# A change to a kernel

A Trainium2 kernel in raw Bass. Each change is traced through the code before it is run; then its result is given, and at the end why.

## The inputs

From the reference program:

~~~python
D_MODEL = 1024
BATCH = 1
SEQ = 256
DEPTH = 1
DEC_BATCH = 8
DEC_SEQ = 1
PAST_LEN = 256
PAGE_SIZE = 128
HEAD_DIM = 64
NSA_HEADS = 8
NSA_KV_HEADS = 2
NSA_GROUP = NSA_HEADS // NSA_KV_HEADS
CMP_BLOCK = 32
CMP_STRIDE = 16
CMP_HIDDEN = 256
SEL_BLOCK = 64
N_SEL = 8
WINDOW = 512
NSA_Q_BLOCK = 64
MOBA_HEADS = 8
MOBA_BLOCK = 256
MOBA_TOPK = 3
MOBA_Q_BLOCK = 32
N_EXPERTS = 32
TOP_K = 4
D_FF = D_MODEL
SWIGLU_LIMIT = 7.0
SWIGLU_ALPHA = 1.702
MOE_BLOCK = 128
ROPE_THETA = 10000.0
EPS = 1e-6
NEG = -1e30
POS_BIG = 1e30
kernel_name = 'nsa_moba_gated_hybrid_moe_step'
~~~

The reference program's inputs, by name, type and shape:

~~~text
x_prompt: float32 [1, 256, 1024]
x_sample: float32 [8, 1, 1024]
cache_nsa_cmp_k: float32 [20, 128, 2, 64]
cache_nsa_cmp_v: float32 [20, 128, 2, 64]
cache_nsa_sel_k: float32 [20, 128, 2, 64]
cache_nsa_sel_v: float32 [20, 128, 2, 64]
cache_nsa_win_k: float32 [8, 256, 2, 64]
cache_nsa_win_v: float32 [8, 256, 2, 64]
cache_moba_k: float32 [20, 128, 8, 64]
cache_moba_v: float32 [20, 128, 8, 64]
page_table: int32 [8, 2]
norm_attn: float32 [1024]
w_in: float32 [1024, 4888]
g_qa: float32 [64]
g_ka: float32 [3, 64]
g_kc: float32 [64]
cmp_pos_k: float32 [32, 64]
cmp_w1_k: float32 [2048, 256]
cmp_w2_k: float32 [256, 64]
cmp_pos_v: float32 [32, 64]
cmp_w1_v: float32 [2048, 256]
cmp_w2_v: float32 [256, 64]
g_qb: float32 [64]
g_kb: float32 [64]
w_up_a: float32 [512, 1024]
w_up_b: float32 [512, 1024]
w_out: float32 [1024, 1024]
norm_ffn: float32 [1024]
w_router: float32 [1024, 32]
b_router: float32 [32]
w_gu: float32 [32, 1024, 2048]
b_gu: float32 [32, 2048]
w_down: float32 [32, 1024, 1024]
b_down: float32 [32, 1024]
~~~

## The kernel

This version passes the check below. Parts that the changes do not touch are left out, as marked.

~~~python
from contextlib import ExitStack
import numpy as np
import concourse.bass as bass
from concourse import mybir
F32 = mybir.dt.float32
I32 = mybir.dt.int32
BF16 = mybir.dt.bfloat16
U32 = mybir.dt.uint32
ALU = mybir.AluOpType
ACT = mybir.ActivationFunctionType
X = mybir.AxisListType.X
P = 128
# ... lines 13 to 43 left out
def constants():
# ... lines 45 to 96 left out
    packed = np.concatenate([np.asarray(a, np.float32).reshape(P, -1) for a in parts.values()], 1)
    return at, np.ascontiguousarray(packed, dtype=np.float32)
def build(nc, t, const_at, const_w):
    ctx = ExitStack()
    with ctx:
        total = 53200
        arena = ctx.enter_context(nc.sbuf_tensor("arena", [P, total], F32))
        banks = ctx.enter_context(nc.psum_tensor("banks", [P, 8, 512], F32))
        def sem(name):
            return ctx.enter_context(nc.semaphore(name))
        dve_chain, chained = sem("dve_chain"), [0]
# ... lines 108 to 212 left out
            eng.dma_start(dst, src).then_inc(stored[group], 16)
            store_count[group] += 16
        head_gain, gain = at(out_at, 7, HD), at(out_at + 448, D)
        xdT = at(out_at + 1472, KC, 32)
        x = at(k_at, NT, D)
        square_out = at(d_at + 4608, D)
        eps, sumsq, rstd = small[:, 8:9], small[:, 0:3], small[:, 4:7]
        x_in, gain_in, n_root, n_scaled, n_turned = [sem(f"n_x{i}") for i in range(NT)], sem("n_gain"), sem("n_root"), sem("n_scaled"), sem("n_turned")
        n_sq, n_kept, n_clear, n_gains = sem("n_sq"), [sem(f"n_kept{i}") for i in range(NT)], sem("n_clear"), sem("n_gains")
        proj_done, tile_out, dec_out, ss_done = sem("proj_done"), sem("p_tile_out"), sem("p_dec_out"), sem("p_ss")
        root_done, rope_done, v_copied = sem("p_root"), sem("p_rope"), sem("p_vcopied")
        p_turned, p_copied = sem("p_turned"), sem("p_copied")
        cache_in = sem("cache_in")
        ROW = 2 * 512 + P
        raw = [at(blk_at + ROW * i, ROW) for i in range(4)]
        squares, xcos, xsin = [at(k_at + ROW * i, ROW) for i in range(2)], at(k_at + 2 * ROW, ROW), at(k_at + 3 * ROW, ROW)
        head_ss = [at(k_at + 4 * ROW + 18 * i, 18) for i in range(2)]
        def tiles(row, w=512):
            return row[:, 0:1024].rearrange("p (t c) -> p t c", t=2)[:, :, 0:w]
        def decoded(row):
            return row[:, 1024:ROW]
        K_CMP, K_WIN, Q_A, Q_B, K_B, V_B = range(6)
        segs = {K_CMP: [(0, 1, slice(0, 32)), (256, 2, slice(64, 96))], K_WIN: [(0, 3, slice(0, 32))]}
        whole_gain = {Q_A: 0, Q_B: 4, K_B: 5}
# ... lines 237 to 243 stand in the diff
            stored[n], store_count[n] = sem(f"stored_{n}"), 0
        cmp_rows = [at(d_at + 2304 * i, 9, NSA_G, 2 * HD) for i in range(2)]
        c_turned, c_out = sem("c_turned"), [sem("c_copied_act"), sem("c_copied_dve")]
        hid_done, h_chain, bent, h_ready = sem("hid_done"), sem("h_chain"), sem("bent"), sem("h_ready")
        packed_done, rows_out, c_ms, c_root, c_normed = sem("packed_done"), sem("rows_out"), sem("c_ms"), sem("c_root"), sem("c_normed")
        c_final, c_kept, c_zero, small_in, prompt_in = sem("c_final"), sem("c_kept"), sem("c_zero"), sem("small_in"), sem("prompt_in")
        rT = [at(k_at + 2432 * i, 19, P) for i in range(2)]
        vcZ, vc_rows = at(k_at + 4096, 4, P), at(k_at + 4608, 2, P)
        pre, cube, bend = ([at(d_at + 1080 * a + 270 * i, 270) for i in range(4)] for a in range(3))
        hidden = [at(d_at + 3240 + 540 * i, 2, NSA_G, 9 * NC) for i in range(2)]
        kc_rows = at(d_at + 4320, 2, P)
        w2 = [at(d_at + 4608 + 128 * i, 2, HD) for i in range(2)]
        pos_rows = [at(d_at + 4864 + P * i, P) for i in range(2)]
# ... lines 257 to 262 stand in the diff
        q_nsa, q_cmp, q_moba = at(blk_at, 576), at(blk_at + 576, 64), at(blk_at + 640, 4, 272)
        p_nsa, p_moba, p_cmp = at(blk_at + 1728, 257), at(blk_at + 1988, 257), at(blk_at + 2248, 120)
        pT_nsa, pT_new, pT_moba = at(blk_at + 2368, 2, 152), at(blk_at + 2672, 152), at(blk_at + 2824, 2, 88)
        pT_mnew, pT_cmp = at(blk_at + 3000, 88), at(blk_at + 3088, 88)
        own_new = at(blk_at + 3176, 2, 8)
        soft = at(blk_at + 3192, 24)
        o_nsa, o_moba = at(blk_at + 3216, 2, P), at(blk_at + 3472, 2, 512)
        sig_nsa = g_nsa
        kT = [at(k_at + 1536 * i, 1536) for i in range(2)]
        q_spread, k_turned, k_out, qk_done = sem("q_spread"), sem("k_turned"), [sem("k_out_act"), sem("k_out_dve")], sem("qk_done")
        gate_e, gate_done, gate_rows, d_min, d_exp = (sem("d_" + x) for x in ("ge", "gd", "gr", "min", "exp"))
        d_prob, d_turned, d_kept, pv_done, o_out, o_turned, o_kept = (sem("d_" + x) for x in ("prob", "turned", "kept", "pv", "oout", "oturned", "okept"))
        units = [("moba", j, 0) for j in range(4)] + [("nsa", j, i) for j in range(4) for i in range(2)]
        UNITS = len(units)
        def blocks_of(unit):
            kind, j, i = unit
            if kind == "moba":
                return [(0, kbT[:, j, :], P, 0), (1, kbT[:, j, :], 2 * P, P)]
            n = P * (i + 1)
            return [(i, ksT, n, 0), (i, kwT, n, n)]
        def out_job(unit):
            return unit[1] if unit[0] == "moba" else 4 + unit[1]
        def closes(unit):
            return unit[0] == "moba" or unit[2] == 1
# ... lines 287 to 301 left out
        def load_expert_slot(eng, e, s, to=None):
            to = s if to is None else to
# ... lines 304 to 323 left out
        def prompt_rows(sp):
            sp.wait_ge(stored[K_CMP], 32 * len(stores[K_CMP]))
# ... lines 326 to 367 left out
        def compress_pool(pool):
# ... lines 369 to 373 left out
            for n in (K_CMP, K_WIN, K_B):
                pool.wait_ge(stored[n], store_count[n])
            nc.gpsimd.memset(at(blk_at, 1728), 0.0).then_inc(q_spread, 1)
            nc.gpsimd.memset(at(blk_at + 2368, 808), 0.0).then_inc(q_spread, 1)
            nc.gpsimd.memset(q_own, 0.0).then_inc(q_spread, 1)
            pool.wait_ge(c_turned, 20)
            nc.gpsimd.memset(kc_rows, 0.0).then_inc(c_zero, 1)
            pool.wait_ge(c_final, 2)
            nc.gpsimd.memset(cmp_p, 0.0).then_inc(cmp_exp, 1)
            pool.wait_ge(pv_done, 2)
            nc.gpsimd.memset(xn2[:, 2, :], 0.0).then_inc(r_clear, 1)
            nc.gpsimd.memset(logits, 0.0).then_inc(r_clear, 1)
            nc.gpsimd.memset(top8, 0.0).then_inc(r_clear, 1)
            nc.gpsimd.memset(chosen, 0.0).then_inc(r_clear, 1)
            pool.wait_ge(bias_in, 16 * 6)
            for step, less in enumerate(("less_first", "less_second", None)):
                nc.gpsimd.tensor_copy(bias_parts[0:SPLIT, :], bias[0:SPLIT, :]).then_inc(bias_split, 1)
                if less:
                    pool.wait_ge(bias_left, step + 1)
            pool.wait_ge(up_done, 16)
            nc.gpsimd.memset(acc, 0.0).then_inc(S["added"], 1)
        def copy_rows(eng, copy, e):
            eng.wait_ge(rope_done, 5)
            for job in range(e, 20, 2):
                eng.wait_ge(c_turned, job + 1)
                if job < 2:
                    eng.wait_ge(c_zero, 2)
# ... lines 401 to 407 stand in the diff
            for job in jobs:
                b, k = divmod(job, 3)
                eng.wait_ge(k_turned, job + 1)
                if b >= 2:
                    eng.wait_ge(qk_done, b - 1)
                copy(kT[b % 2][:, 512 * k:512 * k + 512], banks[:, job % 4, :]).then_inc(k_out[job % 2], 1)
        def compress_pe(pe):
            pe.wait_ge(small_in, 64)
            pe.wait_ge(cache_in, 16 * 64)
            pe.wait_ge(tile_out, 22)
            for job in range(20):
                if job >= 4:
                    pe.wait_ge(c_out[job % 2], job // 2 - 1)
# ... lines 421 to 428 stand in the diff
                mm.then_inc(c_turned, 1)
            pe.wait_ge(dec_out, 17)
            pe.wait_ge(p_copied, 11)
            for i in range(2):
# ... lines 433 to 445 stand in the diff
            if b % 2 == 0:
                pe.wait_ge(ring_in[n % RING], landed[n])
            for k in range(3):
                job = 3 * b + k
                if job >= 4:
                    pe.wait_ge(k_out[job % 2], job // 2 - 1)
                for i in range(4):
                    c = [P * i, 512 + 512 * (i % 2) + P * (i // 2), 512 + 512 * (i % 2) + P * (2 + i // 2)][k]
                    mm = nc.tensor.transpose(banks[:, job % 4, P * i:P * i + P], rows[:, c:c + P], ident)
                mm.then_inc(k_turned, 1)
        def cached_scores(pe, b):
            for e in range(2):
                pe.wait_ge(k_out[e], (3 * b + 3 + 1 - e) // 2)
            keys = kT[b % 2]
            for br in range(2):
                nc.tensor.matmul(banks[64 * br:64 * br + 64, S_NSA, 0:256], q_nsa[:, 64 * b:64 * b + 64], keys[:, 256 * br:256 * br + 256],
                                 start=(b == 0), stop=(b == DB - 1), skip_group_check=True)
            for j in range(4):
                mm = nc.tensor.matmul(banks[32 * j:32 * j + 32, S_MOBA, 0:256], q_moba[:, j, 32 * b:32 * b + 32], keys[:, 512 + 256 * j:768 + 256 * j],
                                      start=(b == 0), stop=(b == DB - 1), skip_group_check=True, tile_position=(0, 32 * j))
            mm.then_inc(qk_done, 1)
        def own_scores(pe):
            for br in range(2):
                nc.tensor.matmul(banks[64 * br:64 * br + 64, 7, 256:256 + DB], q_cmp, (ksT, kwT)[br][:, SEQ:TOK], start=True, stop=True)
            for j in range(4):
                mm = nc.tensor.matmul(banks[32 * j:32 * j + 32, 7, 264:264 + DB], q_own[:, j, :], kbT[:, j, SEQ:TOK], start=True, stop=True, tile_position=(0, 32 * j))
            mm.then_inc(own_done, 1)
        def packed(pe, i):
            pe.wait_ge(h_ready, 4 * (i + 1))
            for part, rows, s0 in pieces:
                n = rows // NC
                for g in range(NSA_G):
                    for m in range(2):
                        mm = nc.tensor.matmul(banks[0:rows, 6 + i, P * part + HD * g:P * part + HD * g + HD],
                                              hidden[i][:, m, g, NC * s0:NC * (s0 + n)], w2[i][:, m, :], start=(m == 0), stop=(m == 1))
            mm.then_inc(packed_done, 1)
        def gate_tile(pe, f):
            if f % 4 == 0:
                pe.wait_ge(ring_in[(GATES + f // 4) % RING], landed[GATES + f // 4])
            if f >= 1:
                pe.wait_ge(g_sig, f)
            w = slot(GATES + f // 4, KC)
            for c in range(KC):
# ... lines 489 to 497 stand in the diff
            turn_keys(pe, 2)
            pe.wait_ge(rows_out, 4)
            own_scores(pe)
            for j in range(4):
                mm = nc.tensor.matmul(banks[:, 6, P * j:P * j + P], const("spread")[0:NC, j, :], vc_rows[0:NC, 0, :], start=True, stop=True)
            mm.then_inc(c_final, 1)
            cached_scores(pe, 1)
            pe.wait_ge(own_summed, 2)
            for i in range(2):
                nc.tensor.matmul(banks[:, S_NSA + i, 256:257], ident, soft[:, 16 + i:17 + i], start=False, stop=True, skip_group_check=True)
            turn_keys(pe, 3)
            cached_scores(pe, 2)
            turn_keys(pe, 4)
            pe.wait_ge(c_normed, 1)
            for part, rows, _ in pieces:
                mm = nc.tensor.transpose(banks[:, 7, NC * part:NC * part + rows], kc_rows[0:rows, part, :], ident[0:rows, 0:rows])
            mm.then_inc(c_final, 1)
            for b in range(3, DB):
                cached_scores(pe, b)
                if b + 2 < DB:
                    turn_keys(pe, b + 2)
            pe.wait_ge(c_kept, 2)
            nc.tensor.matmul(banks[0:64, S_CMP, 0:120], q_cmp, kcT[:, NC:NC + 120], start=True, stop=True)
# ... lines 521 to 612 left out
            for half in range(2):
# ... lines 614 to 626 left out
                for term in range(7):
                    for b in batches:
                        row, w = 32 * (b % 4), 8 * b
                        br, k = divmod(term, 3)
# ... lines 631 to 639 left out
            pe.wait_ge(o_out, 3)
            for n in range(2):
                nc.tensor.transpose(banks[:, 0, P * n:P * n + P], o_nsa[:, n, :], ident)
            for n in range(2):
                for j in range(4):
                    mm = nc.tensor.transpose(banks[:, 1 + n, P * j:P * j + P], o_moba[:, n, P * j:P * j + P], ident)
            mm.then_inc(o_turned, 1)
            gate_tile(pe, 15)
        def merge_pe(pe):
            pe.wait_ge(o_kept, 3)
            pe.wait_ge(g_sig, 16)
            for m in range(KC):
                for x, (o, n) in enumerate(((oaT, UP_A), (obT, UP_B))):
                    if m == 0:
                        pe.wait_ge(ring_in[n % RING], landed[n])
                    if m >= 2:
                        pe.wait_ge(up_scaled, 2 * (m - 2) + x + 1)
                    w = slot(n, 4)
                    for j in range(4):
                        mm = nc.tensor.matmul(banks[:, 4 + 2 * (m % 2) + x, 0:TOK], w[:, j, P * m:P * m + P], o[:, j, :], start=(j == 0), stop=(j == 3))
                    mm.then_inc(up_done, 1)
            route_pe(pe)
        def compress_act(act):
            copy_rows(act, nc.scalar.copy, 0)
# ... lines 664 to 669 stand in the diff
            eng.wait_ge(a_turned, 2 * u + x + 1)
            if u >= 2:
                eng.wait_ge(a_pv, u - 1)
# ... lines 673 to 679 stand in the diff
            copy_keys(act, nc.scalar.copy, (14,))
            act.wait_ge(c_final, 2)
            nc.scalar.copy(kcT, banks[:, 7, 0:NC + 120]).then_inc(c_kept, 1)
            copy_keys(act, nc.scalar.copy, range(16, 24, 2))
            for i, (dst, src, rows) in enumerate(((p_nsa, banks[:, S_NSA, 0:257], P), (p_moba, banks[:, S_MOBA, 0:257], P), (p_cmp[0:64, :], p_cmp[0:64, :], 64))):
                act.wait_ge(d_min, i + 1)
                nc.scalar.activation(dst, src, ACT.Exp, scale=-1.0, bias=soft[0:rows, i:i + 1], accum_out=soft[0:rows, 4 + i:5 + i]).then_inc(d_exp, 1)
            act.wait_ge(cmp_exp, 2)
            flat = cmp_s.rearrange("p a b c -> p (a b c)")
            nc.scalar.activation(flat, flat, ACT.Exp, scale=-1.0).then_inc(cmp_exp, 1)
            def gate(f):
                act.wait_ge(g_done, f + 1)
                nc.scalar.activation(sig[:, f, :], banks[:, B_GATE, 0:TOK], ACT.Tanh, scale=0.5).then_inc(g_sig, 1)
            for u in range(UNITS + 1):
                done = 0
                if u < UNITS:
                    for x in range(2):
                        for k, (i, _, n, c) in enumerate(blocks_of(units[u])):
                            act.wait_ge(a_min, 4 * u + 2 * x + k + 1)
                            p = prob[u % 2][x][:, c:c + n]
                            nc.scalar.activation(p, p, ACT.Exp, scale=-1.0, bias=mins[u % 2][:, 2 * x + k:2 * x + k + 1],
                                                 accum_out=sums[u % 2][:, 2 * x + k:2 * x + k + 1]).then_inc(a_exp, 1)
                            if x == 0 and k == 0 and u >= 1:
                                keep(act, nc.scalar.copy, 0, u - 1)
# ... lines 704 to 725 left out
                    src = banks[half, 1:3, P * j + 2 * j + x:P * j + 2 * j + x + 97:32]
                    last = nc.scalar.copy(obT[half, j, SEQ:TOK].rearrange("p (n b) -> p n b", n=2), src)
            last.then_inc(o_kept, 1)
            gate(15)
        def compress_dve(dve):
            copy_rows(dve, nc.vector.tensor_copy, 1)
            dve.wait_ge(q_spread, 3)
            dve.wait_ge(p_copied, 11)
            for g in range(2):
                half = slice(64 * g, 64 * g + 64)
                src = qaT[half, :, SEQ:TOK].rearrange("p j b -> p b j")
                nc.vector.tensor_copy(q_nsa[half, :].rearrange("p (b x) -> p b x", x=72)[:, :, 4 * g:4 * g + 4], src)
                nc.vector.tensor_copy(q_cmp[half, :].rearrange("p (b x) -> p b x", x=8)[:, :, 4 * g:4 * g + 4], src)
                nc.vector.tensor_copy(q_moba[half].rearrange("p j (b x) -> p j b x", x=34)[:, :, :, g], qbT[half, :, SEQ:TOK])
                last = nc.vector.tensor_copy(q_own[half, :, 0:16].rearrange("p j (b x) -> p j b x", x=2)[:, :, :, g], qbT[half, :, SEQ:TOK])
            last.then_inc(q_spread, 1)
            dve.wait_ge(gate_e, 1)
            flat = sig_nsa.rearrange("p a b -> p (a b)")
            settle(nc.vector.tensor_scalar(flat, flat, 1.0, None, ALU.add))
            nc.vector.reciprocal(flat, flat).then_inc(gate_done, 1)
            for k in range(4):
                dve.wait_ge(hid_done, k + 1)
                bank = banks[:, 4 + k, :]
                settle(nc.vector.tensor_scalar(pre[k], bank[:, 0:270], bank[:, 270:271], None, ALU.add))
# ... lines 750 to 763 stand in the diff
                for part, rows, _ in pieces:
                    nc.vector.tensor_scalar(dst[0:rows, part, :], banks[0:rows, 6 + i, P * part:P * part + P], 0.5, None, ALU.mult).then_inc(rows_out, 1)
            dve.wait_ge(rows_out, 4)
            x = kc_rows.rearrange("p a (g d) -> p (a g) d", d=HD)
            sq = kc_sq.rearrange("p (a d) -> p a d", d=HD)
            settle(nc.vector.tensor_tensor(sq, x, x, ALU.mult))
            settle(nc.vector.tensor_reduce(kc_ss, sq, X, ALU.add))
            nc.vector.tensor_scalar(kc_ss, kc_ss, 1.0 / HD, EPS, ALU.mult, ALU.add).then_inc(c_ms, 1)
            dve.wait_ge(own_done, 1)
            for i in range(2):
                nc.vector.tensor_tensor_reduce(own_new[:, i, :], banks[:, 7, 256 + DB * i:256 + DB * i + DB], const(("own_nsa", "own_moba")[i]), 1.0, 0.0,
                                               ALU.mult, ALU.add, soft[:, 16 + i:17 + i]).then_inc(own_summed, 1)
            copy_keys(dve, nc.vector.tensor_copy, (7,))
            dve.wait_ge(c_root, 1)
            settle(nc.vector.reciprocal(kc_ss, kc_ss))
            settle(nc.vector.tensor_tensor(x, x, kc_ss.unsqueeze(2).broadcast_to([P, 4, HD]), ALU.mult))
            nc.vector.tensor_tensor(x, x, head_gain[:, 6, :].unsqueeze(1).broadcast_to([P, 4, HD]), ALU.mult).then_inc(c_normed, 1)
            dve.wait_ge(c_final, 1)
            nc.vector.tensor_copy(vcZ.rearrange("p a b -> p (a b)"), banks[:, 6, :]).then_inc(c_kept, 1)
            copy_keys(dve, nc.vector.tensor_copy, range(9, 24, 2))
            dve.wait_ge(qk_done, DB)
            for i in range(2):
                nc.vector.tensor_reduce(soft[:, i:i + 1], banks[:, S_NSA + i, 0:257], X, ALU.min).then_inc(d_min, 1)
            dve.wait_ge(gate_rows, 1)
# ... lines 788 to 938 left out
        S = {n: sem("e_" + n) for n in names}
# ... lines 940 to 1000 left out
        def gate_up(pe, q, place, half, scattered=None, between=None, where=None):
# ... lines 1002 to 1008 left out
            for c in range(KC):
                part = c // 2
                to, nth = where(part) if where is not None else (part, place)
# ... lines 1012 to 1021 left out
                if scattered is not None and c == 1:
                    pe.wait_ge(S["atkept"], q)
                    scatter(pe, scattered, q - 1)
                if between is not None:
                    between(c)
# ... lines 1027 to 1068 left out
        def down(pe, q, place, half, picks=pick, product=aT, where=None):
            unless_first(pe, S["ykept"], 2 * q)
            pe.wait_ge(S["atkept"], q + 1)
            for part in range(2):
# ... lines 1073 to 1076 left out
                to, nth = where(part) if where is not None else (4 + part, place)
# ... lines 1078 to 1109 left out
        def keep_out(act, q, half, scattered, items=None):
            act.wait_ge(S["ydone"], q + 1)
            if scattered is not None:
                unless_first(act, S["scat"], 4 * scattered)
            if items is not None:
# ... lines 1115 to 1134 left out
        def select_by_slot(dve, pair, slot_number, items=None):
            dve.wait_ge(S["spread"], pair + 1)
            if items is None:
# ... lines 1138 to 1169 left out
        def route_pe(pe):
# ... lines 1171 to 1173 left out
            def out_half(i, n, between=None):
                for c in range(KC):
                    mm = nc.tensor.matmul(banks[:, 2 * i + n, :], sig[:, c, P * i:P * i + P], slot((OUT_A, OUT_B)[c // 4], 4)[:, c % 4, 512 * n:512 * n + 512],
                                          start=(c == 0), stop=(c == KC - 1))
                    if between is not None and c == KC // 2 - 1:
                        between()
                mm.then_inc(out_done, 1)
            def turn_h(i, chunks, bank, done, turn):
# ... lines 1182 to 1219 left out
        def route_act(act):
            def keep_turned(i, chunks, bank, turn):
                r = ROWS[i]
                act.wait_ge(h_turned, turn)
# ... lines 1224 to 1373 left out
        def experts_pe(pe):
            def step(q, place, before, half, spread_pair=None, scattered=None):
                gate_up(pe, q, place, half, scattered)
                if scattered is not None:
                    pe.wait_ge(S["added"], 4 * scattered + 5)
                if spread_pair is not None:
# ... lines 1380 to 1382 left out
                if spread_pair is not None:
# ... lines 1384 to 1389 left out
                    nc.tensor.matmul(banks[:, 7, 0:1], const("before"), over[:, 1:2], start=True, stop=True).then_inc(l_found, 1)
                if c == 3:
                    pe.wait_ge(l_wanted, 2)
                    nc.tensor.matmul(banks[:, 7, 1:2], const("before"), over[:, 3:4], start=True, stop=True)
# ... lines 1394 to 1555 left out
        def experts_dve(dve):
# ... lines 1557 to 1581 left out
            def step(q, half, slots=None, scattered=None):
                dve.wait_ge(S["gathered"], q + 1)
                select(ranks(q + 1))
                if scattered is not None:
                    add(dve, scattered)
                clip_product(dve, q)
                if slots is not None:
# ... lines 1589 to 1708 left out
        with nc.Block() as block:
            @block.sync
            def _(sp):
# ... lines 1712 to 1733 left out
                def keep_kv(n):
                    sp.wait_ge(rope_done, n + 1)
                    for name, c, j in stores[n]:
                        p_out, s_out = t["p_" + name], t["s_" + name]
                        store(sp, p_out.rearrange("a (t p) h d -> p (a t) (h d)", p=P), tiles(raw[n])[:, :, c:c + KVA], n)
                        dst = s_out.rearrange("a b h d -> (a b) (h d)") if n == K_CMP else s_out[:, SEQ, :, :].rearrange("a h d -> a (h d)")
                        store(sp, dst, decoded(raw[n])[32 * j:32 * j + DB, :], n)
                cached(range(0, 4))
                for n in range(6):
                    sp.wait_ge(proj_done, 3 * (n + 1))
                    load_item(sp, n + RING)
                    if n == 1:
                        keep_kv(K_CMP)
                        cached(range(4, DB))
                    if n == 2:
                        keep_kv(K_WIN)
                        prompt_rows(sp)
                sp.wait_ge(rope_done, 5)
                store(sp, t["p_k_b"].rearrange("a (t p) h d -> p (a t) (h d)", p=P), tiles(raw[0]), K_B)
                for j in range(4):
                    store(sp, t["s_k_b"].rearrange("a b h d -> (a b) (h d)")[:, P * j:P * j + P], decoded(raw[0])[32 * j:32 * j + DB, :], K_B)
                sp.wait_ge(tile_out, 4 * 5 + 2)
                sp.wait_ge(dec_out, 2 * 5 + 7)
                store(sp, t["p_v_b"].rearrange("a (t p) h d -> p (a t) (h d)", p=P), v_moba[:, 0:2, :], V_B)
                store(sp, t["s_v_b"].rearrange("a b h d -> (a b) (h d)"), v_moba[0:DB, 2, :], V_B)
                dense_loads(sp)
                experts_sp(sp)
            @block.tensor
            def _(pe):
                pe.wait_ge(const_in, 16)
                for i in range(NT):
                    r = ROWS[i]
                    pe.wait_ge(n_scaled, i + 1)
                    for c in range(KC):
                        out = banks[:, 2 * i + c // 4, P * (c % 4):P * (c % 4) + P] if i < 2 else banks[:, 6, DB * c:DB * c + DB]
# ... lines 1769 to 1775 stand in the diff
                        return weights[:, c, :].rearrange("p (g j d) -> p j g d", g=NSA_G, j=GRP) if n == Q_A else weights[:, c, :]
                    for i in range(2):
                        if n == 0:
                            pe.wait_ge(n_kept[i], 2)
                        if i == 0:
                            pe.wait_ge(ring_in[n % RING], landed[n])
                        if n >= 2:
                            pe.wait_ge(tile_out, 4 * (n - 2) + 2 * i + 2)
                        out = banks[:, 2 * (n % 2) + i, 0:w]
                        if n == Q_A:
                            out = out.rearrange("p (j g d) -> p j g d", g=NSA_G, j=GRP)
# ... lines 1787 to 1792 stand in the diff
                        pe.wait_ge(dec_out, 2 * (n - 1) + [0, 0, 1, 3, 3, 3][n])
                    for c in range(KC):
                        for j in range(4):
                            q = min(w - P * j, P)
                            if q <= 0:
                                continue
                            out, part = banks[32 * j:32 * j + 32, 4 + n % 2, 0:q], weights[:, c, P * j:P * j + q]
                            if n == Q_A:
                                out, part = out.rearrange("p (g d) -> p g d", g=NSA_G), columns(c)[:, j]
                            mm = nc.tensor.matmul(out, xdT[:, c, :], part, start=(c == 0), stop=(c == KC - 1), tile_position=(0, 32 * j))
                    mm.then_inc(proj_done, 1)
                def turn(n):
                    pe.wait_ge(rope_done, n + 1)
                    row = raw[n % 4]
                    for k in range(jobs_of[n]):
                        job = jobs_before[n] + k
                        if job >= 2:
                            pe.wait_ge(p_copied, job - 1)
                        bank = banks[:, 6 + job % 2, :]
                        if n in (K_CMP, K_WIN):
                            c0 = 256 if n == K_CMP else 0
                            for i in range(2):
                                nc.tensor.transpose(bank[:, P * i:P * i + P], tiles(row)[:, i, c0:c0 + P], ident)
                            mm = nc.tensor.transpose(bank[:, 256:384], decoded(row), ident)
                        elif k < 2:
                            for j in range(2):
                                for i in range(2):
                                    c0 = P * (2 * k + j)
                                    mm = nc.tensor.transpose(bank[:, 256 * j + P * i:256 * j + P * i + P], tiles(row)[:, i, c0:c0 + P], ident)
# ... lines 1822 to 1831 stand in the diff
                experts_pe(pe)
            @block.scalar
            def _(act):
                for i in range(NT):
                    r = ROWS[i]
                    act.wait_ge(x_in[i], 16)
                    nc.scalar.activation(square_out[0:r, :], x[0:r, i, :], ACT.Square, accum_out=sumsq[0:r, i:i + 1]).then_inc(n_sq, 1)
                    act.wait_ge(n_sq, i + 1)
                    if i == 0:
                        act.wait_ge(n_clear, 1)
                    nc.scalar.activation(rstd[0:r, i:i + 1], sumsq[0:r, i:i + 1], ACT.Sqrt, scale=1.0 / D, bias=eps[0:r, :]).then_inc(n_root, 1)
# ... lines 1843 to 1849 stand in the diff
                        act.wait_ge(v_copied, 1)
                        act.wait_ge(stored[K_CMP], 32 * len(stores[K_CMP]))
                    if n < V_B and n >= 2:
                        act.wait_ge(ss_done, n - 1)
                    for i in range(2):
                        act.wait_ge(proj_done, 3 * n + i + 1)
                        src = banks[:, 2 * (n % 2) + i, 0:w]
                        if n == V_B:
                            nc.scalar.copy(v_moba[:, i, :], src).then_inc(tile_out, 1)
# ... lines 1859 to 1864 stand in the diff
                        rows = 64 if n == K_WIN else P
                        if n == 0:
                            act.wait_ge(n_clear, 5)
                        nc.scalar.copy(decoded(raw[n % 4])[0:rows, :], bank[0:rows, 0:P]).then_inc(dec_out, 1)
                        nc.scalar.activation(decoded(squares[n % 2])[0:rows, :], bank[0:rows, 0:P], ACT.Square).then_inc(dec_out, 1)
                    if n == K_CMP:
                        nc.scalar.copy(v_sel[0:DB, 2, :], bank[96:96 + DB, 0:P]).then_inc(dec_out, 1)
                    if n == K_WIN:
                        nc.scalar.copy(v_win[0:DB, 2, :], bank[32:32 + DB, 0:P]).then_inc(dec_out, 1)
                        nc.scalar.copy(g_nsa[0:DB, 2, :], bank[64:64 + DB, 0:24]).then_inc(dec_out, 1)
                    if n == V_B:
                        for j in range(4):
                            nc.scalar.copy(v_moba[0:DB, 2, P * j:P * j + P], bank[32 * j:32 * j + DB, 0:P]).then_inc(dec_out, 1)
                def roots(n):
                    act.wait_ge(ss_done, n + 1)
                    nc.scalar.activation(head_ss[n % 2], head_ss[n % 2], ACT.Sqrt, scale=1.0 / HD, bias=eps).then_inc(root_done, 1)
                def copies(n):
                    for k in range(jobs_of[n]):
                        job = jobs_before[n] + k
                        act.wait_ge(p_turned, job + 1)
                        bank = banks[:, 6 + job % 2, :]
                        if n in (K_CMP, K_WIN):
                            dst, j = (ksT, 2) if n == K_CMP else (kwT, 0)
                            nc.scalar.copy(dst[:, 0:SEQ], bank[:, 0:SEQ])
                            nc.scalar.copy(dst[:, SEQ:TOK], bank[:, 256 + 32 * j:256 + 32 * j + DB]).then_inc(p_copied, 1)
                        elif k < 2:
# ... lines 1891 to 1902 stand in the diff
                experts_act(act)
            @block.gpsimd
            def _(pool):
                nc.gpsimd.memset(eps, EPS).then_inc(n_clear, 1)
                nc.gpsimd.memset(xdT, 0.0).then_inc(n_clear, 1)
                nc.gpsimd.memset(g_nsa, 0.0).then_inc(n_clear, 1)
                nc.gpsimd.memset(decoded(raw[K_WIN]), 0.0).then_inc(n_clear, 1)
                nc.gpsimd.memset(head_ss[K_WIN], 1.0).then_inc(n_clear, 1)
                pool.wait_ge(n_clear, 5)
                pool.wait_ge(tile_out, 4)
                nc.gpsimd.tensor_copy(v_sel[:, 0:2, :], tiles(raw[K_CMP])[:, :, 384:512]).then_inc(v_copied, 1)
                pool.wait_ge(tile_out, 8)
                nc.gpsimd.tensor_copy(v_win[:, 0:2, :], tiles(raw[K_WIN])[:, :, 128:256]).then_inc(v_copied, 1)
                nc.gpsimd.tensor_copy(g_nsa[:, 0:2, :], tiles(raw[K_WIN])[:, :, 256:280]).then_inc(v_copied, 1)
                compress_pool(pool)
            @block.vector
            def _(dve):
                for i in range(NT):
                    r = ROWS[i]
                    dve.wait_ge(n_root, i + 1)
                    settle(nc.vector.reciprocal(rstd[0:r, i:i + 1], rstd[0:r, i:i + 1]))
                    if i == 0:
                        dve.wait_ge(gain_in, 16)
                    nc.vector.scalar_tensor_tensor(x[0:r, i, :], x[0:r, i, :], rstd[0:r, i:i + 1], gain[0:r, :], ALU.mult, ALU.mult).then_inc(n_scaled, 1)
# ... lines 1927 to 1944 left out
                for n in range(5):
# ... lines 1946 to 1948 left out
                    if n == K_WIN:
# ... lines 1950 to 1990 left out
                attend_dve(dve)
# ... lines 1992 to 2003 left out
def kernel(**inputs):
    import concourse.bacc as _bacc
    from concourse.bass_utils import run_bass_kernel_spmd as _run
    const_at, packed = constants()
    nc = _bacc.Bacc("TRN2", target_bir_lowering=False, num_devices=1)
    arrays, t = {"const": packed}, {}
# ... lines 2010 to 2015 left out
    build(nc, t, const_at, packed.shape[1])
    r = _run(nc, [arrays], core_ids=[0])
    return tuple(r.results[0][name] for name, _ in _OUTPUTS)
~~~

## The check

Each version is built for the chip and then run in the instruction-level simulator with its race detector on. The run must end, and the outputs must be finite and agree with the reference within bounds. A version can fail by a data race, a semaphore race, a deadlock, NaN or inf, wrong values, a read of memory that it has not written, or a refusal by the build. The simulator fills memory that was never written with NaN and refuses most reads of bytes that still belong to an earlier tile.

## Change 1, to the kernel above

~~~diff
--- before.py
+++ after.py
@@ -237,7 +237,7 @@
         dec_copies = {K_CMP: 1, K_WIN: 2, V_B: 4}
         jobs_of = {K_CMP: 1, K_WIN: 1, Q_A: 3, Q_B: 3, K_B: 3}
         jobs_before = [0, 1, 2, 5, 8]
-        turned_in = {2: [K_CMP, K_WIN], 3: [Q_A], 4: [Q_B], 5: [K_B]}
+        turned_in = {2: [K_CMP, K_WIN], 3: [Q_A], 4: [Q_B]}
         turned_to = {Q_A: qaT, Q_B: qbT, K_B: kbT}
         stores = {K_CMP: [("k_c", 0, 0), ("v_c", 128, 1), ("k_s", 256, 2), ("v_s", 384, 3)], K_WIN: [("k_w", 0, 0), ("v_w", 128, 1)]}
         for n in (K_CMP, K_WIN, K_B, V_B):
@@ -257,6 +257,7 @@
         kc_sq, kc_ss = at(d_at + 5120, 2 * P), at(d_at + 5376, 4)
         q_own = at(d_at + 5384, 4, 32)
         own_done, own_summed = sem("own_done"), sem("own_summed")
+        cmp_jobs = [(0, q) for q in range(1, 9)] + [(1, q) for q in range(1, 4)] + [(0, 0)] + [(1, q) for q in range(4, 9)] + [(1, 0)]
         pieces = [(0, NC, 0), (1, 120, 9 - 8)]
         GELU_C = float(np.sqrt(2.0 / np.pi))
         oaT, obT = at(out_at, 4, TOK), at(out_at + 4 * TOK, 4, TOK)
@@ -401,7 +402,7 @@
                     pairs = rT[job][:, 18, :].rearrange("p (r c) -> p c r", c=CST_R)
                     copy(pairs[:, 0:2, :], banks[:, job % 4, 0:CST_R].rearrange("p (c r) -> p c r", r=8)).then_inc(c_out[e], 1)
                 else:
-                    i, q = divmod(job - 2, 9)
+                    i, q = cmp_jobs[job - 2]
                     pairs = rT[i][:, 2 * q:2 * q + 2, :].rearrange("p a (r c) -> p a c r", c=CST_R)
                     copy(pairs, banks[:, job % 4, 0:2 * P].rearrange("p (a c r) -> p a c r", a=NSA_G, r=8)).then_inc(c_out[e], 1)
         def copy_keys(eng, copy, jobs):
@@ -421,8 +422,8 @@
                 if job < 2:
                     mm = nc.tensor.transpose(banks[:, job % 4, 0:CST_R], pos_rows[job][0:CST_R, :], ident[0:CST_R, 0:CST_R])
                 else:
-                    i, q = divmod(job - 2, 9)
-                    if job == 2:
+                    i, q = cmp_jobs[job - 2]
+                    if q == 0:
                         pe.wait_ge(prompt_in, 64)
                     for g in range(NSA_G):
                         mm = nc.tensor.transpose(banks[:, job % 4, P * g:P * g + P], cmp_rows[i][:, q, g], ident)
@@ -433,13 +434,15 @@
                 w1 = slot(6 + i, 16)
                 pe.wait_ge(ring_in[(6 + i) % RING], landed[6 + i])
                 for e in range(2):
-                    pe.wait_ge(c_out[e], [6, 10][i])
+                    pe.wait_ge(c_out[e], [7, 10][i])
                 for m in range(2):
                     for r in range(CST_R):
                         first = CST_R * (r % 8) + r // 8
                         mm = nc.tensor.matmul(banks[:, 4 + 2 * i + m, 0:19 * NC].rearrange("p (s c) -> p s c", c=NC), w1[:, r, P * m:P * m + P],
                                               rT[i][:, :, first:first + NC], start=(r == 0), stop=(r == CST_R - 1))
                     mm.then_inc(hid_done, 1)
+                    if (i, m) == (1, 0):
+                        turn_keys(pe, 0)
         def turn_keys(pe, b):
             n = KEYS + b // 2
             rows = cached_rows(n, b % 2)
@@ -489,9 +492,8 @@
                 mm = nc.tensor.matmul(banks[:, B_GATE, 0:TOK], w[:, c, P * (f % 4):P * (f % 4) + P], xnT[:, c, :], start=(c == 0), stop=(c == KC - 1))
             mm.then_inc(g_done, 1)
         def attend_pe(pe):
-            turn_keys(pe, 0)
+            packed(pe, 0)
             turn_keys(pe, 1)
-            packed(pe, 0)
             packed(pe, 1)
             pe.wait_ge(q_spread, 4)
             cached_scores(pe, 0)
@@ -664,6 +666,8 @@
             act.wait_ge(v_copied, 3)
             nc.scalar.activation(sig_nsa, sig_nsa, ACT.Exp, scale=-1.0).then_inc(gate_e, 1)
             for k in range(4):
+                if k == 2:
+                    copy_keys(act, nc.scalar.copy, (0, 2))
                 act.wait_ge(bent, k + 1)
                 nc.scalar.activation(bend[k], cube[k], ACT.Tanh, scale=GELU_C).then_inc(h_chain, 1)
         def keep(eng, copy, x, u):
@@ -673,7 +677,7 @@
             n = sum(b[2] for b in blocks_of(units[u]))
             copy(probT[u % 2][x][:, 0:n], banks[:, B_T + x, 0:n]).then_inc(a_kept[x], 1)
         def attend_act(act):
-            copy_keys(act, nc.scalar.copy, (0, 2, 4, 6))
+            copy_keys(act, nc.scalar.copy, (4, 6))
             act.wait_ge(c_ms, 1)
             nc.scalar.activation(kc_ss, kc_ss, ACT.Sqrt).then_inc(c_root, 1)
             copy_keys(act, nc.scalar.copy, (8, 10, 12))
@@ -750,14 +754,15 @@
                 settle(nc.vector.tensor_tensor(cube[k], pre[k], pre[k], ALU.mult))
                 settle(nc.vector.tensor_scalar(cube[k], cube[k], 0.044715, 1.0, ALU.mult, ALU.add))
                 nc.vector.tensor_tensor(cube[k], cube[k], pre[k], ALU.mult).then_inc(bent, 1)
-        def attend_dve(dve):
-            copy_keys(dve, nc.vector.tensor_copy, (1, 3, 5))
-            for k in range(4):
+                if k == 2:
+                    copy_keys(dve, nc.vector.tensor_copy, (1,))
                 dve.wait_ge(h_chain, k + 1)
                 view = lambda a, g: a.rearrange("p (s g c) -> p s g c", s=9, g=NSA_G)[:, :, g, :]
                 for g in range(NSA_G):
                     nc.vector.scalar_tensor_tensor(hidden[k // 2][:, k % 2, g, :].rearrange("p (s c) -> p s c", c=NC), view(bend[k], g), 1.0,
                                                    view(pre[k], g), ALU.add, ALU.mult).then_inc(h_ready, 1)
+        def attend_dve(dve):
+            copy_keys(dve, nc.vector.tensor_copy, (3, 5))
             dve.wait_ge(c_zero, 3)
             for i, dst in enumerate((kc_rows, vc_rows)):
                 dve.wait_ge(packed_done, i + 1)
@@ -1769,7 +1774,7 @@
                         mm = nc.tensor.transpose(out, x[0:r, i, P * c:P * c + P], ident[0:r, 0:r])
                         if c % 4 == 3:
                             mm.then_inc(n_turned, 1)
-                def project(n):
+                def project(n, between=None):
                     w = BLOCK_W[n]
                     weights = ring[:, n % RING, 0:KC * w].rearrange("p (c n) -> p c n", c=KC)
                     def columns(c):
@@ -1787,6 +1792,8 @@
                         for c in range(KC):
                             mm = nc.tensor.matmul(out, xnT[:, c, P * i:P * i + P], columns(c), start=(c == 0), stop=(c == KC - 1))
                         mm.then_inc(proj_done, 1)
+                    if between is not None:
+                        between()
                     if n == 0:
                         pe.wait_ge(n_kept[2], 2)
                     if n >= 2:
@@ -1822,10 +1829,11 @@
                         else:
                             mm = nc.tensor.transpose(bank[:, 0:P], decoded(row), ident)
                         mm.then_inc(p_turned, 1)
-                for n in range(6):
+                for n in range(5):
                     project(n)
                     for m in turned_in.get(n, []):
                         turn(m)
+                project(V_B, lambda: turn(K_B))
                 compress_pe(pe)
                 attend_pe(pe)
                 merge_pe(pe)
@@ -1843,7 +1851,7 @@
                 for i in range(2):
                     act.wait_ge(n_turned, 2 * i + 1)
                     nc.scalar.copy(xnT[:, 0:4, P * i:P * i + P], banks[:, 2 * i, :].rearrange("p (c n) -> p c n", c=4)).then_inc(n_kept[i], 1)
-                def evacuate(n):
+                def evacuate(n, between=None):
                     w = BLOCK_W[n]
                     if n == K_B:
                         act.wait_ge(p_turned, 1)
@@ -1859,6 +1867,8 @@
                             continue
                         nc.scalar.copy(tiles(raw[n % 4], w)[:, i, :], src).then_inc(tile_out, 1)
                         nc.scalar.activation(tiles(squares[n % 2], w)[:, i, :], src, ACT.Square).then_inc(tile_out, 1)
+                    if between is not None:
+                        between()
                     act.wait_ge(proj_done, 3 * n + 3)
                     bank = banks[:, 4 + n % 2, :]
                     if n < V_B:
@@ -1891,12 +1901,12 @@
                             nc.scalar.copy(turned_to[n][:, 2 * k:2 * k + 2, 0:SEQ], bank.rearrange("p (j c) -> p j c", j=2)).then_inc(p_copied, 1)
                         else:
                             nc.scalar.copy(turned_to[n][:, :, SEQ:TOK], bank[:, 0:P].rearrange("p (j b) -> p j b", j=4)[:, :, 0:DB]).then_inc(p_copied, 1)
-                for n in range(6):
+                for n in range(5):
                     evacuate(n)
                     for m in turned_in.get(n, []):
                         copies(m)
-                    if n < V_B:
-                        roots(n)
+                    roots(n)
+                evacuate(V_B, lambda: copies(K_B))
                 compress_act(act)
                 attend_act(act)
                 route_act(act)
~~~

### Trace

1. The diff, hunk by hunk.
 - `turned_in` loses entry 5. K_B is no longer turned after project 5.
 - `cmp_jobs` gives a new order for jobs 2 to 19: (0,1..8), (1,1..3), (0,0), (1,4..8), (1,0).
 - `copy_rows` and `compress_pe` look `i, q` up there. The `prompt_in` wait moves from `job == 2` to `q == 0`.
 - The `c_out` thresholds change from [6, 10] to [7, 10].
 - `turn_keys(pe, 0)` moves in after hidden matmul (1, 0), using banks 0 to 2 and `k_turned`.
 - `attend_pe`: `packed(pe, 0)` now comes before `turn_keys(pe, 1)`. It writes bank 6 and waits on `h_ready`.
 - Act copies key jobs 0 and 2 at k == 2 of the tanh loop. `attend_act` keeps (4, 6).
 - DVE: the `hidden` / `h_ready` work joins the `pre` loop over k, with key job 1 copied at k == 2. `attend_dve` keeps (3, 5).
 - `project` and `evacuate` gain `between`, and V_B passes `turn(K_B)` and `copies(K_B)`.

2. Is `cmp_jobs` a permutation? Its length is 8 + 3 + 1 + 5 + 1 = 18, which covers jobs 2 to 19. Every (i, q) with q 0..8 occurs once: i=0 has 1..8 and 0, i=1 has 1..3, 4..8 and 0. PE and both copiers use the same list, so the mapping agrees.

3. Does threshold 7 cover rT[0]? Its last job is list index 11, job 13. Odd jobs 1, 3, ..., 13 are seven, and even jobs 0, ..., 12 are seven. So `c_out[e] >= 7` covers job 13 and the pos job 0. For i=1, ten per engine is all twenty jobs. Both counts close.

4. Does any q read prompt rows before `prompt_in`? Only slots q=0 changed their guard; jobs 13 and 19 wait for 64, and the others rely on `pe.wait_ge(cache_in, 16 * 64)`. The writers of `cmp_rows` are in lines left out. The split of prompt to q=0 and cache to 1..8 fits DB = 8, but the loader itself is unseen.

5. Ring order for the early `turn_keys(pe, 0)`: it waits `ring_in[n % RING]` for KEYS, with hid_done at 3. A cycle needs the load of KEYS to depend on hid_done 4. The loads follow `load_item(sp, n + RING)` in `sync`, then `dense_loads`, which is left out. Item 7 sharing its slot with KEYS would be one way to trouble; this cannot be settled from printed lines.

6. Does the early key copy overwrite rT? kT[0] is k_at 0..1536. rT[0] is 0..2432 and rT[1] is 2432..4864. kT[0] lies inside rT[0], last read by the matmuls for i=0. Those precede the transposes on PE, and the TensorE page of the Trainium skill states that matmuls complete in program order, so `eng.wait_ge(k_turned, job + 1)` orders the copy after them. kT[1] (1536..3072) touches rT[1], but its jobs 3 to 5 are issued after hidden matmul (1, 1). Banks 0 to 2 were released by `c_out >= 10`.

7. Waits around k == 2. PE issues hid_done 3, then key jobs 0, 1, 2 without any wait on an engine (job < 4). Act at k=2 waits k_turned 1 and 3, then bent 3. DVE at k=2 does `bent` 3, then key job 1 (k_turned 2), then h_chain 3. At k=0, bent 1, h_chain 1, h_ready 2; at k=3, hid_done 4, bent 4, h_chain 4, h_ready 8. No cycle appears here.

8. Does `h_ready` still mean what `packed` takes it to mean? The reader of the hidden banks is DVE:
 `bank = banks[:, 4 + k, :]`
 `settle(nc.vector.tensor_scalar(pre[k], bank[:, 0:270], bank[:, 270:271], ...))`
 So k=0..3 read banks 4, 5, 6, 7. The writers afterwards are
 `pe.wait_ge(h_ready, 4 * (i + 1))` and `matmul(banks[0:rows, 6 + i, ...], start=(m == 0), ...)`.
 packed(0) writes bank 6, packed(1) bank 7.
 Before the change, the first `h_ready` increment came in `attend_dve`, after all four `pre` reads, so `h_ready >= 4` implied that banks 6 and 7 had been read.
 Now `h_ready` rises by 2 inside each k (NSA_G = 2): 2 after k=0, 4 after k=1. The `pre[2]` read of bank 6 is the next work after that. The wait value 4 is therefore met before DVE has read bank 6.

9. Does another wait order PE behind the k=2 read? PE between hidden (1, 0) and `packed(pe, 0)`: `hid_done` 3, `turn_keys(pe, 0)` with only the ring wait, the sixteen matmuls of (1, 1) and `hid_done` 4. Then `attend_pe` opens with `packed(pe, 0)`. The `c_out` wait stands before m=0. None of these is an increment that DVE makes after its read of bank 6: `k_out[1]` for job 1 and `bent` 3 come later, yet PE does not wait on them here. In the old order `turn_keys(pe, 1)` stood before `packed` and its job 5 waits k_out[1] >= 1; after the move that stands behind.

10. Do the bytes meet? With 270 = 2 * 9 * NC, NC is 15. `pieces` write rows 0..15 at columns 0..128 and rows 0..120 at columns 128..256 of bank 6. DVE reads all 128 partitions, columns 0..270. They overlap in the same bytes, besides sharing bank and quadrants. The PSUM page of the Trainium skill says two engines on one bank × quadrant at once raise a collision, with no arbitration, and colliding readers mostly get wrong data. If PE is already parked at `h_ready >= 4`, it writes bank 6 just as DVE starts on `pre[2]`; if it is late, nothing still orders the two.

11. packed(1) for completeness: bank 7, `h_ready >= 8`, which follows k=3's read. That one closes. `hidden[0]` is complete at h_ready 4, so the operands of packed(0) are sound; only its destination is not free.

12. K_B between the V_B tiles and its decode part: PE waits rope_done 5, which depends on `roots(4)`, issued by Act before `evacuate(V_B)`. Turn job 10 waits p_copied 9, which is Act's copy of job 8. Act reaches that after the tile copies for proj_done 16 and 17, both already issued. The decode bank is 5, the turn banks 6 and 7. `dec_out` for n=5 waits 8 + 3 = 11, met by n up to 3 (3 + 4 + 2 + 2). No cycle.

13. Weighing: the reorder, thresholds, key copy and V_B interleave close on the printed lines; only the ring load stays unseen. The fault is step 8: `packed(pe, 0)` overwrites bank 6 with nothing ordering it after DVE's `pre[2]` read. The missing order holds on every schedule, so the race detector is expected to report a PE write against a DVE read on PSUM bank 6. Wrong values would only be a later consequence.

Verdict before the run: it fails with a data race (chance of passing: 4 in 100).

### Result

The version failed with a data race.

~~~text
PsumBankConflict: PSUM bank conflict (core 0): PE WRITE(banks) and the earlier DVE READ(banks) both use PSUM bank 6, partitions 0-31, and nothing orders them: the earlier instruction is DVE instruction #120 and engine PE is only synchronized with DVE instructions through #119.
Prior Instruction I-5640 : DVE TensorScalarPtr wait:S[hid_done]>=3 out=[dt.float32@arena_set+47543:[[53200, 128], [1, 270]]] in=[dt.float32@banks_set+3072:[[4096, 128], [1, 270]], dt.float32@banks_set+3342:[[4096, 128], [1, 1]]] op0=AluOpType.add reverse0=False op1=AluOpType.bypass reverse1=False apply_transpose=False is_tensor_scalar_addr=False is_scalar_tensor_tensor=False is_tensor_tensor_scan=False negate_second_output=False  update:S[dve_chain]++1
Current Instruction I-2093 :  PE Matmult wait:S[h_ready]>=4 out=[dt.float32@banks_set+3072:[[4096, 15], [1, 64]]] in=[dt.float32@arena_set+51611:[[53200, 128], [1, 64]], dt.float32@arena_set+50243:[[53200, 128], [1, 15]]] start_tensor_calc=True stop_tensor_calc=False tile_size=(128, 32) tile_position=(0, 0) 
~~~

## Trying a fix

Steps 8 and 9 found it: I-2093 is `packed(pe, 0)`, passing `h_ready` >= 4 after k=1; DVE #120, I-5640 under `hid_done` >= 3, is the `pre[2]` read of bank 6. PE must wait for `bent` 3, issued after that read settles.

~~~diff
--- before.py
+++ after.py
@@ -493,4 +493,5 @@
             mm.then_inc(g_done, 1)
         def attend_pe(pe):
+            pe.wait_ge(bent, 3)
             packed(pe, 0)
             turn_keys(pe, 1)
~~~

`bent` reaches 3 only after the settled `pre[2]` read, so PE's write to bank 6 is ordered. DVE needs only `hid_done` 3 and Act's first two `h_chain` increments before it, so no cycle arises. The fourth `bent` increment follows the third on DVE. `packed(pe, 1)` still has `h_ready` 8 for bank 7. The run already passed the early `turn_keys(pe, 0)`. The remaining risk is a later conflict in left-out lines, hidden by this one. Chance of passing: 88 in 100.

The patched version passed the check.

The run confirms the cure: the wait adds the missing order before `packed(pe, 0)`, and no second fault showed; a chip was not tried. Given up is running that call ahead of `bent` 3; the new order of calls stays. The forecast's "DVE needs only `hid_done` 3 and Act's first two `h_chain` increments" is false: `compress_dve` first also waits for `q_spread` 3, `p_copied` 11 and `gate_e` 1.

## Why change 1 failed

The Trainium skill's PSUM page decides it: accesses of two engines to one bank and quadrant must be ordered, since the hardware does not arbitrate and a colliding reader mostly gets wrong data. A chip is harmed whenever the two overlap, and also where PE's write lands before DVE has read the same bytes; how often either would happen was not run. Before the change every `h_ready` increment stood in `attend_dve`, behind all four `pre` reads, so the threshold protected the bank as well as the data.

The trace in hindsight. The forecast before the first run was right. Steps 8 and 9 decided it, and step 10 named the bytes that meet.

Two statements are false. Step 4 says "Only slots q=0 changed their guard", but the old `prompt_in` wait at `job == 2` stood ahead of every later job on PE, so the slots now in jobs 2 to 12 lost it too. Step 13 says "only the ring load stays unseen"; step 4 had also left the loader of `cmp_rows` unseen, so two places stayed open.

Those two doubts rested on left-out lines. The patched version keeps the new job order and the early `turn_keys(pe, 0)` and passed, so both are settled for the simulator, not for a chip.

To carry over. When a semaphore's increments move from after a loop into it, list everything that its old threshold implied beyond the data it names, such as PSUM banks already read, and check that the waiter's destination is still free at the same value.
